# A change to a kernel

A Trainium2 kernel in raw Bass for eight cores. Each change is traced through the code before it is run; then its result is given, and at the end why.

## The inputs

From the reference program:

~~~python
D_MODEL = 1024
BATCH = 16
SEQ = 2048
DEPTH = 1
D_MIX = D_MODEL
D_CONV = D_MIX // 2
CONV_WIDTH = 31
D_POOL = D_MIX - D_CONV
POOL_WINDOWS = (2, 4, 8, 16)
POOL_GROUPS = len(POOL_WINDOWS)
POOL_GROUP_DIM = D_POOL // POOL_GROUPS
D_IN = 2 * D_CONV + D_POOL
N_MEM = 256
XATTN_HEADS = 4
XATTN_HEAD_DIM = D_MODEL // XATTN_HEADS
D_FF = 2816
FFN_CONV_WIDTH = 3
EPS = 1e-6
def setup_inputs(seed: int = 0) -> dict:
    key = jax.random.key(seed)
    ks = jax.random.split(key, 24)
    f32 = jnp.float32
    def nrm(k, shape, scale):
        return jax.random.normal(k, shape, f32) * scale
    def gain(k, shape):
        return 1.0 + 0.05 * jax.random.normal(k, shape, f32)
    L = DEPTH
    return {
        "x": jax.random.normal(ks[0], (BATCH, SEQ, D_MODEL), f32),
        "mem": jax.random.normal(ks[1], (BATCH, N_MEM, D_MODEL), f32),
        "norm_mix_g": gain(ks[2], (L, D_MODEL)),
        "w_in": nrm(ks[3], (L, D_MODEL, D_IN), D_MODEL ** -0.5),
        "conv_dw_w": nrm(ks[4], (L, CONV_WIDTH, D_CONV), CONV_WIDTH ** -0.5),
        "conv_dw_b": nrm(ks[5], (L, D_CONV), 0.02),
        "conv_ln_g": gain(ks[6], (L, D_CONV)),
        "conv_ln_b": nrm(ks[7], (L, D_CONV), 0.02),
        "pool_w": nrm(ks[8], (L, POOL_GROUPS, POOL_GROUP_DIM, POOL_GROUP_DIM), POOL_GROUP_DIM ** -0.5),
        "pool_scale": gain(ks[9], (L, D_POOL)),
        "w_out": nrm(ks[10], (L, D_MIX, D_MODEL), D_MIX ** -0.5),
        "norm_xattn_g": gain(ks[11], (L, D_MODEL)),
        "norm_mem_g": gain(ks[12], (L, D_MODEL)),
        "w_q": nrm(ks[13], (L, D_MODEL, D_MODEL), D_MODEL ** -0.5),
        "w_kv": nrm(ks[14], (L, D_MODEL, 2 * D_MODEL), D_MODEL ** -0.5),
        "w_o": nrm(ks[15], (L, D_MODEL, D_MODEL), D_MODEL ** -0.5),
        "norm_ffn_g": gain(ks[16], (L, D_MODEL)),
        "w_up": nrm(ks[17], (L, D_MODEL, 2 * D_FF), D_MODEL ** -0.5),
        "ffn_dw_w": nrm(ks[18], (L, FFN_CONV_WIDTH, 2 * D_FF), FFN_CONV_WIDTH ** -0.5),
        "ffn_dw_b": nrm(ks[19], (L, 2 * D_FF), 0.02),
        "w_down": nrm(ks[20], (L, D_FF, D_MODEL), D_FF ** -0.5),
        "norm_final_g": gain(ks[21], (D_MODEL,)),
    }
~~~

## The kernel

This version passes the check below. Parts that the changes do not touch are left out, as marked.

~~~python
import numpy as np
from contextlib import ExitStack
import concourse.bass as bass
import concourse.mybir as mybir
from concourse.bass_utils import run_bass_kernel_spmd
F32 = mybir.dt.float32
BF16 = mybir.dt.bfloat16
I32 = mybir.dt.int32
AF = mybir.ActivationFunctionType
ALU = mybir.AluOpType
AX = mybir.AxisListType
NCORES = 8
NSEQ = 2
D = 1024
KD = 8
SEQ = 2048
BT = 512
NB = NSEQ * SEQ // BT
BPS = SEQ // BT
NTILE = NB * 4
NMEM = 256
DFF = 2816
NFF = DFF // 128
CW = 31
NJ = 9
EPS = 1e-6
WRING = 6
NA = 4
DOWN_AT = (1, 4, 7, 10, 13, 16, 19, 21)
T3_AT = (8, 11, 14, 17)
V_GMIX, V_GX, V_GMEM, V_GFFN = 0, 8, 16, 24
V_CB, V_LNG, V_LNB, V_PSC = 32, 48, 64, 80
V_FW = 84
V_FB = V_FW + 44 * 3
V_CW = V_FB + 44
V_N = V_CW + 16 * NJ * 4
class Sig:
    def __init__(self, sem, table, first):
        self.sem = sem
        self.n = 0
        self.table = table
        self.first = first
    def ev(self, key, by=1):
        self.n += by
        self.table[key] = self.n
        return self.sem, by
    def at(self, key):
        return self.sem, (self.table.get(key, 1) if self.first else self.table[key])
def build_program():
    tables = {}
    emit_program(tables, True)
    return emit_program(tables, False)
def emit_program(tables, first):
    nc = bass.Bass("TRN2", target_bir_lowering=False)
    dx = nc.dram_tensor("x", [NSEQ, SEQ, D], F32, kind="ExternalInput").ap()
    dmem = nc.dram_tensor("mem", [NSEQ, NMEM, D], F32, kind="ExternalInput").ap()
    dvec = nc.dram_tensor("vecs", [128, V_N], F32, kind="ExternalInput").ap()
    dgfin = nc.dram_tensor("gfinb", [128, D], F32, kind="ExternalInput").ap()
    dw_in = nc.dram_tensor("w_in", [128, 12, KD, 128], F32, kind="ExternalInput").ap()
    dpoolw = nc.dram_tensor("pool_w", [128, 4, 128], F32, kind="ExternalInput").ap()
    dw_out = nc.dram_tensor("w_out", [128, KD, D], F32, kind="ExternalInput").ap()
    dw_qt = nc.dram_tensor("w_qt", [128, KD, D], F32, kind="ExternalInput").ap()
    dw_k = nc.dram_tensor("w_k", [128, KD, D], F32, kind="ExternalInput").ap()
    dw_v = nc.dram_tensor("w_v", [128, KD, D], F32, kind="ExternalInput").ap()
    dw_o = nc.dram_tensor("w_o", [128, KD, D], F32, kind="ExternalInput").ap()
    dw_up = nc.dram_tensor("w_up", [NFF * 128, 2 * D], F32, kind="ExternalInput").ap()
    dw_down = nc.dram_tensor("w_down", [128, NFF, D], F32, kind="ExternalInput").ap()
    dx1 = nc.dram_tensor("x1", [NSEQ, SEQ, D], F32, kind="Internal").ap()
    dx2 = nc.dram_tensor("x2", [NSEQ, SEQ, D], F32, kind="Internal").ap()
    dwub = nc.dram_tensor("wub", [NFF * 128, 2 * D], BF16, kind="Internal").ap()
    dwb = [nc.dram_tensor("wb%d" % i, [128, KD, D], BF16, kind="Internal").ap() for i in range(4)]
    dout = nc.dram_tensor("out", [NSEQ, SEQ, D], F32, kind="ExternalOutput").ap()
    with ExitStack() as st:
# ... lines 74 to 76 left out
        def alloc(shape, dt, at):
            sz = 2 if dt == BF16 else 4
            for s_ in shape[1:]:
                sz *= s_
            off = at[0]
            at[0] += (sz + 31) // 32 * 32
            assert at[0] <= top, ("SBUF overflow", at[0] - top)
            nalloc[0] += 1
            return nc.alloc_sbuf_tensor_at("t%d" % nalloc[0], list(shape), dt, offset=off)
# ... lines 86 to 92 left out
        poolw = alloc([128, 4, 128], BF16, cur)
# ... lines 94 to 112 left out
        xin = alloc([128, 4, D], F32, o)
# ... lines 114 to 121 left out
        Z = alloc([128, 2, 16, 136], BF16, o)
        o = [F0]
        w_out = alloc([128, KD, D], BF16, o)
        xr = alloc([128, 4, D], F32, o)
# ... lines 126 to 135 left out
        KT = alloc([128, KD, BT], BF16, o)
        A = alloc([128, 2, KD, D], BF16, o)
        assert o[0] <= C0
        VW = alloc([128, 2, KD, D], BF16, [E0])
# ... lines 140 to 142 left out
        VT = alloc([128, KD, BT], BF16, o)
# ... lines 144 to 162 left out
        P = alloc([128, 2, 4, NMEM], BF16, o)
        PT = alloc([128, 2, KD, 128], BF16, o)
# ... lines 165 to 167 left out
        ptb = [st.enter_context(nc.psum_tensor("ptb%d" % i, [128, 1024], BF16)) for i in range(2)]
        pmb = [st.enter_context(nc.psum_tensor("pmb%d" % i, [128, 512], F32)) for i in range(6)]
        def sig(name):
            return Sig(st.enter_context(nc.semaphore("s_" + name)), tables.setdefault(name, {}), first)
        cst, cwd, cwv, dgx = sig("cst"), sig("cwd"), sig("cwv"), sig("dgx")
        d_vec, d_gain, d_pw, d_gf = sig("d_vec"), sig("d_gain"), sig("d_pw"), sig("d_gf")
        d_win = [sig("d_win%d" % i) for i in range(6)]
        d_wout, d_wk, d_wqt, d_wv, d_wo, d_wdn = sig("d_wout"), sig("d_wk"), sig("d_wqt"), sig("d_wv"), sig("d_wo"), sig("d_wdn")
        d_wub = [sig("d_wub%d" % i) for i in range(4)]
        d_wb = [sig("d_wb%d" % i) for i in range(4)]
        d_xin = [sig("d_xin%d" % i) for i in range(4)]
        d_xr = [sig("d_xr%d" % i) for i in range(4)]
        d_st = [sig("d_st%d" % i) for i in range(4)]
# ... lines 181 to 184 left out
        nr, sq, rv, hn, tr, te = sig("nr"), sig("sq"), sig("rv"), sig("hn"), sig("tr"), sig("te")
        m_gate, th_, m_val, glu, m_pool, ucp = sig("m_gate"), sig("th"), sig("m_val"), sig("glu"), sig("m_pool"), sig("ucp")
# ... lines 187 to 193 left out
        PB = {}
        TB = {}
        def vcol(c0, n=1):
            return vecs[:, c0:c0 + n]
        def rcol(ph, t):
            return ("mix", "att", "ffn", "fin").index(ph) * 32 + t if ph != "mem" else 128 + t
        def ahead(t):
            return ("att", t) if t < NTILE else ("ffn", t - NTILE)
        def mix_rows(d, b, i):
            r0 = (b % BPS) * BT
            return d[b // BPS, r0:r0 + BT, :].rearrange("(m p) n -> p m n", p=4)[i]
        def rows(d, t):
            r0 = (t % (SEQ // 128)) * 128
            return d[t // (SEQ // 128), r0:r0 + 128, :]
        def tensor(e):
# ... lines 209 to 211 left out
            def bank(key, sg, done):
                i = ring[0] % 6
                ring[0] += 1
                if i in hold:
                    e.wait_ge(*hold[i][0].at(hold[i][1]))
                hold[i] = (sg, done)
                PB[key] = pmb[i]
                return pmb[i]
            def tbank(key, sg):
                i = ring[1] % 2
                ring[1] += 1
                if i in thold:
                    e.wait_ge(*thold[i][0].at(thold[i][1]))
                thold[i] = (sg, key)
                TB[key] = ptb[i]
                return ptb[i]
            def mms(out, pairs):
                n = len(pairs)
                for i, (l, r) in enumerate(pairs):
                    ins = e.matmul(out, lhsT=l, rhs=r, start=(i == 0), stop=(i == n - 1))
                return ins
            def transposes(ph, t):
                key = (ph, t)
                e.wait_ge(*hn.at(key))
                tb = tbank(key, te)
                for k in range(KD):
                    ins = e.transpose(out=tb[:, k * 128:(k + 1) * 128], in_=hb[:, t % 2, k * 128:(k + 1) * 128], identity=ident[:])
                ins.then_inc(*tr.ev(key))
            def stage1(b):
                e.wait_ge(*te.at(("mix", b * 4 + 3)))
                h = hT[:, b % 2]
                for c in range(4):
# ... lines 244 to 247 left out
                    bk = bank(("val", b, c), glu, (b, c))
                    mms(bk[:], [(w_in[:, 2 * c + 1, k, :], h[:, k, :]) for k in range(KD)]).then_inc(*m_val.ev((b, c)))
                for g in range(4):
                    if b == 0 and g % 2 == 0:
# ... lines 252 to 256 left out
            def poolproj(b):
                if b == 0:
                    e.wait_ge(*d_pw.at(0))
                for g in range(4):
                    e.wait_ge(*pled.at((b, g)))
                    bk = bank(("pp", b, g), psc, (b, g))
                    mms(bk[:], [(poolw[:, g, :], plT[b % 2][:, g, :])]).then_inc(*m_pp.ev((b, g)))
            def conv(b):
                if b == 0:
# ... lines 266 to 277 left out
            def stat(b):
                e.wait_ge(*lred.at((b, 1)))
                bk = bank(("stat", b), lsm, (b, 2))
                e.matmul(bk[:, 0:256], lhsT=blk[:], rhs=lsum[:].rearrange("p a m -> p (a m)"), start=True, stop=True).then_inc(*m_stat.ev(b))
            def wout(b, g):
                if g == 0:
                    if b == 0:
                        e.wait_ge(*d_wout.at(0))
                    e.wait_ge(*psc.at((b, 3)))
                    e.wait_ge(*d_y.at(b))
                i, hf = g // 2, g % 2
                bk = bank(("wout", b, g), xw, (b, g))
                mms(bk[:], [(yT[:, k, i * 128:(i + 1) * 128], w_out[:, k, hf * 512:(hf + 1) * 512]) for k in range(KD)]).then_inc(*m_wout.ev((b, g)))
            def keys(b):
                e.wait_ge(*te.at(("mem", 3)))
                e.wait_ge(*d_wk.at(0))
                for c in range(KD):
                    bk = bank(("k", c), kted if c % 2 else kte, c)
                    mms(bk[:], [(wk[:, k, c * 128:(c + 1) * 128], memT[:, k, :]) for k in range(KD)]).then_inc(*m_k.ev(c))
                    if c == KD - 2:
                        stat(b)
            def fold_q():
                e.wait_ge(*d_wqt.at(0))
                for h in range(4):
                    e.wait_ge(*kte.at(2 * h))
                    e.wait_ge(*kted.at(2 * h + 1))
                    for k in range(KD):
                        bk = bank(("a", h, k), ated if k % 2 else ate, (h, k))
                        mms(bk[:], [(wqt[:, 2 * h + cc, k * 128:(k + 1) * 128], KT[:, 2 * h + cc, :]) for cc in range(2)]).then_inc(*m_a.ev((h, k)))
            def values():
                e.wait_ge(*d_wv.at(0))
                for c in range(KD):
                    bk = bank(("vt", c), vted if c % 2 else vte, c)
                    mms(bk[:], [(wv[:, k, c * 128:(c + 1) * 128], memT[:, k, :]) for k in range(KD)]).then_inc(*m_vt.ev(c))
            def fold_o(s):
                e.wait_ge(*d_wo.at(0))
                e.wait_ge(*vte.at(6))
                e.wait_ge(*vted.at(7))
                for kk in range(KD):
                    h, kc = kk // 2, kk % 2
                    for hf in range(2):
                        bk = bank(("vw", s, kk, hf), vwed if hf else vwe, (s, kk))
                        mms(bk[:], [(VT[:, 2 * h + cc, s * 256 + kc * 128:s * 256 + (kc + 1) * 128], wo[:, 2 * h + cc, hf * 512:(hf + 1) * 512])
                                    for cc in range(2)]).then_inc(*m_vw.ev((s, kk, hf)))
            def scores(t):
                b, i = t // 4, t % 4
                s = b // BPS
                if t == 0:
                    e.wait_ge(*ate.at((3, 6)))
                    e.wait_ge(*ated.at((3, 7)))
                e.wait_ge(*te.at(("att", t)))
                for hf in range(2):
                    bk = bank(("s", t, hf), pex, (t, 2 * hf + 1))
                    mms(bk[:], [(hT2[:, b % 2, k, i * 128:(i + 1) * 128], A[:, s, k, hf * 512:(hf + 1) * 512]) for k in range(KD)]).then_inc(*m_s.ev((t, hf)))
            def probs_t(t):
                e.wait_ge(*psl.at(t))
                tb = tbank(("pt", t), pte)
                for kk in range(KD):
                    h, kc = kk // 2, kk % 2
                    ins = e.transpose(out=tb[:, kk * 128:(kk + 1) * 128], in_=P[:, t % 2, h, kc * 128:(kc + 1) * 128], identity=ident[:])
                ins.then_inc(*m_pt.ev(t))
            def att_out(t):
                s = t // (NTILE // 2)
                if t == 0:
                    e.wait_ge(*vwe.at((1, 7)))
                    e.wait_ge(*vwed.at((1, 7)))
                e.wait_ge(*pte.at(("pt", t)))
                for hf in range(2):
                    bk = bank(("o", t, hf), xo, (t, hf))
                    mms(bk[:], [(PT[:, t % 2, kk, :], VW[:, s, kk, hf * 512:(hf + 1) * 512]) for kk in range(KD)]).then_inc(*m_o.ev((t, hf)))
            def up(b, j):
                n = b * NFF + j
                e.wait_ge(*d_wup[n % WRING].at(n))
                for xi in range(2):
                    bk = bank(("up", b, j, xi), fc2, (b, j, xi))
                    mms(bk[:], [(wup[n % WRING][:, k, xi, :], hT2[:, b % 2, k, :]) for k in range(KD)]).then_inc(*m_up.ev((b, j, xi)))
            def down(b, g):
                if g == 0:
                    if b == 0:
                        e.wait_ge(*d_wdn.at(0))
                    e.wait_ge(*fgt.at((b, NFF - 1)))
                i, hf = g // 2, g % 2
                bk = bank(("dn", b, g), xd, (b, g))
                mms(bk[:], [(actT[b % 2][:, j, i * 128:(i + 1) * 128], wdn[:, j, hf * 512:(hf + 1) * 512]) for j in range(NFF)]).then_inc(*m_dn.ev((b, g)))
# ... lines 362 to 410 left out
        def scalar(e):
            hblast = {}
            jklast = []
            def square(ph, t, src):
                c = rcol(ph, t)
                if jklast:
                    e.wait_ge(*sq.at(jklast.pop()))
                e.activation(out=jk[:], in_=src, func=AF.Square, scale=1.0 / 32.0, accum_out=ssb[:, c:c + 1]).then_inc(*sq.ev((ph, t)))
                jklast.append((ph, t))
            def normed(ph, t, src):
                c = rcol(ph, t)
                e.wait_ge(*rv.at((ph, t)))
                if t % 2 in hblast:
                    e.wait_ge(*tr.at(hblast[t % 2]))
                e.activation(out=hb[:, t % 2, :], in_=src, func=AF.Copy, scale=rstd[:, c:c + 1]).then_inc(*hn.ev((ph, t)))
                hblast[t % 2] = (ph, t)
            def tanh(b, c):
                if c >= 2 or b:
                    e.wait_ge(*glu.at((b, c - 2) if c >= 2 else (b - 1, c + 2)))
                e.wait_ge(*m_gate.at((b, c)))
                e.activation(out=th[:, c % 2, :], in_=PB["gate", b, c][:], func=AF.Tanh, scale=0.5).then_inc(*th_.ev((b, c)))
            def upool(b, g):
                e.wait_ge(*m_pool.at((b, g)))
                if b:
                    e.wait_ge(*pled.at((b - 1, g)))
                    e.wait_ge(*uhal.at(b))
                e.copy(out=upT[:, g, :, 4:132], in_=PB["pool", b, g][:].rearrange("p (a m) -> p a m", a=4)).then_inc(*ucp.ev((b, g)))
            def conv_sq(b, h):
                e.wait_ge(*hc_.at((b, 2 * h + 1)))
                if b:
                    e.wait_ge(*lred.at((b - 1, 1)))
                e.activation(out=hsq[:, 8 * h:8 * h + 8, :], in_=hc[:, 8 * h:8 * h + 8, :], func=AF.Square).then_inc(*hsq_.ev((b, h)))
            def pscale(b):
                if b:
                    e.wait_ge(*m_wout.at((b - 1, 7)))
                for g in range(4):
                    e.wait_ge(*m_pp.at((b, g)))
                    e.activation(out=yT[:, 4 + g, :], in_=PB["pp", b, g][:], func=AF.Copy, scale=vcol(V_PSC + g)).then_inc(*psc.ev((b, g)))
            def silu(b, h):
                if b and h == 0:
                    e.wait_ge(*d_y.at(b - 1))
                e.wait_ge(*lap2.at((b, h)))
                for ct in range(8 * h, 8 * h + 8):
                    ins = e.activation(out=ysl[:, ct, :], in_=hc[:, ct, :], func=AF.Silu, scale=vcol(V_LNG + ct), bias=vcol(V_LNB + ct))
                    if ct % 4 == 3:
                        ins.then_inc(*yln.ev((b, ct // 4)))
            def exps(t):
                for h in range(4):
                    if h == 0:
                        e.wait_ge(*sneg.at(t))
                        if t >= 2:
                            e.wait_ge(*m_pt.at(t - 2))
                        if t >= 4:
                            e.wait_ge(*srec.at(t - 4))
                    e.activation(out=P[:, t % 2, h, :], in_=PB["s", t, h // 2][:, (h % 2) * 256:(h % 2) * 256 + 256], func=AF.Exp,
                                 bias=smx[:, t % 4, h:h + 1], accum_out=ssm[:, t % 4, h:h + 1]).then_inc(*pex.ev((t, h)))
            def probs_out(t):
                e.wait_ge(*m_pt.at(t))
                if t >= 2:
                    e.wait_ge(*m_o.at((t - 2, 1)))
                e.copy(out=PT[:, t % 2].rearrange("p k q -> p (k q)"), in_=TB["pt", t][:]).then_inc(*pte.ev(("pt", t)))
# ... lines 472 to 476 left out
                    e.wait_ge(*fgt.at(((n - NA) // NFF, (n - NA) % NFF)))
                e.wait_ge(*m_up.at((b, j, xi)))
                if b % BPS != BPS - 1:
                    if b % BPS:
                        e.wait_ge(*fhe.at((b - 1, j // (NFF // 2))))
                    e.copy(out=fH[:, xi, j, :], in_=bk[:, 510:512]).then_inc(*fhs.ev((b, ch)))
                e.activation(out=aGV[n % NA][:, xi, :], in_=bk[:], func=AF.Identity, scale=vcol(V_FW + ch * 3 + 2),
                             bias=vcol(V_FB + ch)).then_inc(*fa.ev((b, j, xi)))
            def gate_silu(n):
                b, j = n // NFF, n % NFF
                e.wait_ge(*fc2.at((b, j, 0)))
                e.activation(out=aGV[n % NA][:, 0, :], in_=aGV[n % NA][:, 0, :], func=AF.Silu).then_inc(*fsi.ev((b, j)))
            for t in range(8):
                e.wait_ge(*d_xin[t % 4].at(("mix", t)))
                square("mix", t, xin[:, t % 4, :])
                if 1 <= t <= 3:
                    normed("mix", t - 1, xin[:, t - 1, :])
                if t == 3:
                    normed("mix", 3, xin[:, 3, :])
            e.wait_ge(*d_gain.at(0))
            e.wait_ge(*d_vec.at(0))
            for it in range(NB):
                for c in range(4):
                    tanh(it, c)
                    if it >= 2 and c in (1, 2):
                        silu(it - 2, c - 1)
                for g in range(4):
                    if it + 1 < NB:
                        normed("mix", (it + 1) * 4 + g, xin[:, g, :])
                    upool(it, g)
                if it >= 1:
                    conv_sq(it - 1, 0)
                    conv_sq(it - 1, 1)
                for i in range(4):
                    if it + 2 < NB:
                        e.wait_ge(*d_xin[i].at(("mix", (it + 2) * 4 + i)))
                        square("mix", (it + 2) * 4 + i, xin[:, i, :])
                    elif it + 2 == NB:
                        e.wait_ge(*d_xin[i].at(("mem", i)))
                        square("mem", i, xin[:, i, :])
                if it >= 1:
                    pscale(it - 1)
            for i in range(4):
                normed("mem", i, xin[:, i, :])
            silu(NB - 2, 0)
            silu(NB - 2, 1)
            conv_sq(NB - 1, 0)
            conv_sq(NB - 1, 1)
            for c in range(0, KD, 2):
                e.wait_ge(*m_k.at(c))
                e.copy(out=KT[:, c, :], in_=PB["k", c][:]).then_inc(*kte.ev(c))
            silu(NB - 1, 0)
# ... lines 529 to 539 left out
            for s in range(2):
# ... lines 541 to 543 left out
                if s == 0:
                    for t in range(5):
                        e.wait_ge(*d_xb[t].at(("att", t)))
                        square("att", t, xb[:, t, :])
                    for t in range(4):
                        normed("att", t, xb[:, t, :])
            for t in range(NTILE):
                exps(t)
                if t + 4 < NTILE + 4:
                    normed(*ahead(t + 4), xb[:, (t + 4) % 8, :])
                if t + 5 < NTILE + 4:
                    e.wait_ge(*d_xb[(t + 5) % 8].at(ahead(t + 5)))
                    square(*ahead(t + 5), xb[:, (t + 5) % 8, :])
                probs_out(t)
            for b in range(NB):
                for j in range(NFF):
# ... lines 560 to 564 left out
                    if b + 1 < NB:
                        if j in (2, 3, 4, 5):
                            t = (b + 1) * 4 + j - 2
                            e.wait_ge(*d_xb[t % 4].at(("ffn", t)))
                            square("ffn", t, xb[:, t % 4, :])
                        if j + 1 in T3_AT:
                            t = (b + 1) * 4 + T3_AT.index(j + 1)
                            normed("ffn", t, xb[:, t % 4, :])
                    if b and j in DOWN_AT and DOWN_AT.index(j) % 2:
                        i = DOWN_AT.index(j) // 2
                        e.wait_ge(*xd.at((b - 1, 2 * i + 1)))
                        square("fin", (b - 1) * 4 + i, xb[:, 4 + i, :])
            gate_silu(NB * NFF - 1)
            for i in range(4):
                e.wait_ge(*xd.at((NB - 1, 2 * i + 1)))
                square("fin", (NB - 1) * 4 + i, xb[:, 4 + i, :])
        def vector(e):
            def rsqrt(key, x, y, t):
# ... lines 583 to 597 left out
                return ins
            def root(ph, t0, n):
                c = rcol(ph, t0)
                e.wait_ge(*sq.at((ph, t0 + n - 1)))
                rsqrt((ph, t0), ssb[:, c:c + n], rstd[:, c:c + n], nrt[:, c:c + n]).then_inc(*rv.ev((ph, t0)))
                for i in range(1, n):
                    rv.table[ph, t0 + i] = rv.table[ph, t0]
            def evict(ph, t, dst, gcol):
                e.wait_ge(*tr.at((ph, t)))
                src = TB[ph, t][:].rearrange("p (k t) -> p k t", k=KD)
                if gcol is None:
                    e.tensor_copy(dst, src).then_inc(*te.ev((ph, t)))
                else:
                    e.tensor_tensor(out=dst, in0=src, in1=vecs[:, gcol:gcol + KD].unsqueeze(2).to_broadcast([128, KD, 128]),
                                    op=ALU.mult).then_inc(*te.ev((ph, t)))
            def table(ct):
                e.tensor_tensor(out=convw[:, ct], in0=mask.unsqueeze(1).to_broadcast([128, NJ * 4, 32]),
                                in1=vcol(V_CW + ct * NJ * 4, NJ * 4).unsqueeze(2).to_broadcast([128, NJ * 4, 32]),
                                op=ALU.mult).then_inc(*cwv.ev(ct if ct < 15 else "all"))
            def glu_out(b, c):
                e.wait_ge(*th_.at((b, c)))
                e.wait_ge(*m_val.at((b, c)))
                if b and c == 0:
                    e.wait_ge(*d_Z[(b - 1) % 2].at(b - 1))
                e.scalar_tensor_tensor(out=glT[:, c, :], in0=th[:, c % 2, :], scalar=1.0, in1=PB["val", b, c][:],
                                       op0=ALU.add, op1=ALU.mult).then_inc(*glu.ev((b, c)))
            def conv_out(b, q):
                e.wait_ge(*m_conv.at((b, q)))
                if b:
                    e.wait_ge(*yln.at((b - 1, q)))
                e.tensor_tensor(out=hc[:, q * 4:q * 4 + 4, :], in0=PB["conv", b, q][:].rearrange("p (k m) -> p k m", k=4),
                                in1=vcol(V_CB + q * 4, 4).unsqueeze(2).to_broadcast([128, 4, 128]), op=ALU.add).then_inc(*hc_.ev((b, q)))
            def reduce(b, a):
                if a == 0:
                    e.wait_ge(*hc_.at((b, 3)))
                    if b:
                        e.wait_ge(*m_stat.at(b - 1))
                else:
                    e.wait_ge(*hsq_.at((b, 1)))
                src = hsq if a else hc
                e.tensor_reduce(out=lsum[:, a, :], in_=src[:].rearrange("p c m -> p m c"), axis=AX.X, op=ALU.add).then_inc(*lred.ev((b, a)))
# ... lines 639 to 652 left out
            def lnapply(b, h):
                v = hc[:, 8 * h:8 * h + 8, :]
                e.tensor_tensor(out=v, in0=v, in1=lst[:, 0, :].unsqueeze(1).to_broadcast([128, 8, 128]), op=ALU.subtract).then_inc(*lap.ev((b, h)))
                e.wait_ge(*lap.at((b, h)))
                e.wait_ge(*lsm.at((b, 3)))
                e.tensor_tensor(out=v, in0=v, in1=lst[:, 2, :].unsqueeze(1).to_broadcast([128, 8, 128]), op=ALU.mult).then_inc(*lap2.ev((b, h)))
            def add(sg, done, key, dst):
                e.wait_ge(*sg.at(key[1:]))
                e.tensor_tensor(out=dst, in0=PB[key][:], in1=dst, op=ALU.add).then_inc(*done.ev(key[1:]))
            def wout_add(b, g):
                i, hf = g // 2, g % 2
                if hf == 0:
                    e.wait_ge(*d_xr[i].at((b, i)))
                add(m_wout, xw, ("wout", b, g), xr[:, i, hf * 512:(hf + 1) * 512])
            def softmax(t):
                for hf in range(2):
                    e.wait_ge(*m_s.at((t, hf)))
                    if t >= 4 and hf == 0:
                        e.wait_ge(*pex.at((t - 4, 3)))
                    e.tensor_reduce(out=smx[:, t % 4, 2 * hf:2 * hf + 2], in_=PB["s", t, hf][:].rearrange("p (h n) -> p h n", h=2),
                                    axis=AX.X, op=ALU.max, negate=True).then_inc(*(sneg if hf else smax).ev(t))
            def probs_scale(t):
                e.wait_ge(*pex.at((t, 3)))
                e.reciprocal(out=ssm[:, t % 4, :], in_=ssm[:, t % 4, :]).then_inc(*srec.ev(t))
                e.wait_ge(*srec.at(t))
                for h in range(4):
                    ins = e.tensor_scalar(out=P[:, t % 2, h, :], in0=P[:, t % 2, h, :], scalar1=ssm[:, t % 4, h:h + 1], scalar2=None, op0=ALU.mult)
                ins.then_inc(*psl.ev(t))
            def att_add(t):
                for hf in range(2):
                    add(m_o, xo, ("o", t, hf), xb[:, t % 8, hf * 512:(hf + 1) * 512])
            def taps(b, j, xi):
# ... lines 685 to 689 left out
                if b % BPS:
                    e.wait_ge(*fed.at(key))
                else:
                    e.wait_ge(*fa.at(key))
                e.scalar_tensor_tensor(out=a[:, 1:512], in0=bk[:, 0:511], scalar=vcol(V_FW + ch * 3 + 1), in1=a[:, 1:512],
# ... lines 695 to 698 left out
            def down_add(b, g):
                i, hf = g // 2, g % 2
                if hf == 0:
                    e.wait_ge(*d_xb[4 + i].at(("res", b * 4 + i)))
                add(m_dn, xd, ("dn", b, g), xb[:, 4 + i, hf * 512:(hf + 1) * 512])
            def final(b, i):
                t = b * 4 + i
                if t == 0:
                    e.wait_ge(*d_gf.at(0))
                e.wait_ge(*rv.at(("fin", t)))
                c = rcol("fin", t)
                e.scalar_tensor_tensor(out=xb[:, 4 + i, :], in0=xb[:, 4 + i, :], scalar=rstd[:, c:c + 1], in1=gfinb[:],
                                       op0=ALU.mult, op1=ALU.mult).then_inc(*fin.ev((b, i)))
            for i in range(4):
                root("mix", i, 1)
                if i == 0:
                    e.wait_ge(*d_gain.at(0))
                    e.wait_ge(*cst.at("mask"))
                else:
                    evict("mix", i - 1, hT[:, 0, :, (i - 1) * 128:i * 128], V_GMIX)
            evict("mix", 3, hT[:, 0, :, 384:512], V_GMIX)
            e.tensor_scalar(out=gx16[:], in0=vcol(V_GX, KD), scalar1=1.0 / 16.0, scalar2=None, op0=ALU.mult).then_inc(*dgx.ev(0))
            e.wait_ge(*d_vec.at(0))
            for it in range(NB):
                for c in range(4):
                    glu_out(it, c)
                    if it == 0:
                        table(8 + 2 * c)
                        table(9 + 2 * c)
                    if c == 1:
                        if it + 1 < NB:
                            root("mix", (it + 1) * 4, 4)
                        else:
                            root("mem", 0, 4)
                if it + 1 < NB:
                    for i in range(4):
                        evict("mix", (it + 1) * 4 + i, hT[:, (it + 1) % 2, :, i * 128:(i + 1) * 128], V_GMIX)
                if it >= 1:
                    for q in range(4):
                        conv_out(it - 1, q)
                    reduce(it - 1, 0)
                for g in range(8):
# ... lines 741 to 750 left out
            for i in range(4):
                evict("mem", i, memT[:, :, i * 128:(i + 1) * 128], V_GMEM)
            for q in range(4):
                conv_out(NB - 1, q)
# ... lines 755 to 788 left out
            for t in range(NTILE):
# ... lines 790 to 794 left out
                if t + 4 < NTILE + 4:
                    b, i = ((t + 4) // 4) % NB, t % 4
                    evict(*ahead(t + 4), hT2[:, b % 2, :, i * 128:(i + 1) * 128], V_GFFN if t + 4 >= NTILE else None)
                if t + 5 < NTILE + 4:
                    root(*ahead(t + 5), 1)
# ... lines 800 to 829 left out
        def gpsimd(e):
            def tree(b):
                for g in range(4):
                    w = 2 << g
                    u = upT[:, g]
                    e.wait_ge(*ucp.at((b, g)))
                    if g == 0:
                        e.wait_ge(*uhal.at(b))
                    if g or b:
                        e.wait_ge(*pled.at((b, g - 1) if g else (b - 1, 3)))
                    a, z = tmp[:, 0], tmp[:, 1]
                    e.tensor_tensor(out=a[:, 1:4, :], in0=u[:, 1:4, :], in1=u[:, 0:3, :], op=ALU.add)
                    e.tensor_tensor(out=a[:, 0, 1:132], in0=u[:, 0, 1:132], in1=u[:, 3, 0:131], op=ALU.add).then_inc(*ptree.ev((b, g, 0)))
                    e.wait_ge(*ptree.at((b, g, 0)))
                    if g >= 1:
                        e.tensor_tensor(out=z[:, 2:4, 1:132], in0=a[:, 2:4, 1:132], in1=a[:, 0:2, 1:132], op=ALU.add)
                        e.tensor_tensor(out=z[:, 0:2, 1:132], in0=a[:, 0:2, 1:132], in1=a[:, 2:4, 0:131], op=ALU.add).then_inc(*ptree.ev((b, g, 1)))
                        e.wait_ge(*ptree.at((b, g, 1)))
                        a, z = z, a
                    for lvl in range(2, g + 1):
                        sh = lvl - 1
                        lo = 1 << (lvl - 1)
                        e.tensor_tensor(out=z[:, :, lo:132], in0=a[:, :, lo:132], in1=a[:, :, lo - sh:132 - sh], op=ALU.add).then_inc(*ptree.ev((b, g, lvl)))
                        e.wait_ge(*ptree.at((b, g, lvl)))
                        a, z = z, a
                    head = 4 if b % BPS == 0 else 0
                    e.tensor_scalar(out=z[:, :, 4 + head:132], in0=a[:, :, 4 + head:132], scalar1=1.0 / w, scalar2=None, op0=ALU.mult)
                    if head:
                        e.tensor_tensor(out=z[:, :, 4:8], in0=a[:, :, 4:8], in1=invc[:, g], op=ALU.mult)
                    e.engine_nop().then_inc(*ptree.ev((b, g, "mean")))
                    e.wait_ge(*ptree.at((b, g, "mean")))
                    if b >= 2:
                        e.wait_ge(*m_pp.at((b - 2, g)))
                    e.tensor_tensor(out=plT[b % 2][:, g, :].rearrange("p (a m) -> p a m", a=4), in0=z[:, :, 4:132], in1=u[:, :, 4:132],
                                    op=ALU.subtract).then_inc(*pled.ev((b, g)))
                if b + 1 < NB and (b + 1) % BPS:
                    e.wait_ge(*pled.at((b, 3)))
                    e.tensor_copy(upT[:, :, :, 0:4], upT[:, :, :, 128:132]).then_inc(*uhal.ev(b + 1))
                elif b + 1 < NB:
                    e.wait_ge(*pled.at((b, 3)))
                    e.memset(upT[:, :, :, 0:4], 0.0).then_inc(*uhal.ev(b + 1))
            def halo(b):
                if b >= 2:
                    e.wait_ge(*m_conv.at((b - 2, 3)))
                if b % BPS == 0:
                    e.memset(Z[:, b % 2, :, 0:8], 0.0).then_inc(*zhal.ev(b))
                else:
                    e.wait_ge(*d_Z[(b - 1) % 2].at(b - 1))
                    e.tensor_copy(Z[:, b % 2, :, 0:8], Z[:, (b - 1) % 2, :, 128:136]).then_inc(*zhal.ev(b))
            def halo_taps(b, part):
# ... lines 880 to 887 left out
                if b or part:
                    e.wait_ge(*fhe.at((b, 0) if part else (b - 1 - (b % BPS == 0), 1)))
                e.tensor_tensor(out=hE1[:], in0=hl[:, :, :, 1], in1=w[:, :, :, 1], op=ALU.mult)
                e.tensor_tensor(out=o[:, :, :, 0], in0=hl[:, :, :, 0], in1=w[:, :, :, 0], op=ALU.mult).then_inc(*htp.ev((b, part)))
# ... lines 892 to 894 left out
            def halo_add(b, j, xi):
                a = aGV[(b * NFF + j) % NA][:, xi, 0:2]
                e.wait_ge(*fa.at((b, j, xi)))
                e.wait_ge(*fhe.at((b - 1, j // (NFF // 2))))
                e.tensor_tensor(out=a, in0=a, in1=hE[:, b % 2, xi, j, :], op=ALU.add).then_inc(*fed.ev((b, j, xi)))
            def gate_mul(n):
                b, j = n // NFF, n % NFF
                if b >= 2 and j == 0:
                    e.wait_ge(*m_dn.at((b - 2, 7)))
                e.wait_ge(*fc2.at((b, j, 1)))
                e.wait_ge(*fsi.at((b, j)))
                e.tensor_tensor(out=actT[b % 2][:, j, :], in0=aGV[n % NA][:, 0, :], in1=aGV[n % NA][:, 1, :], op=ALU.mult).then_inc(*fgt.ev((b, j)))
            def cast_wup(i):
                e.dma_start(out=dwub[i * 704:(i + 1) * 704], in_=dw_up[i * 704:(i + 1) * 704]).then_inc(*d_wub[i].ev(0, 16))
            def load_win(i):
                e.dma_start(out=w_in[:, 2 * i:2 * i + 2], in_=dw_in[:, 2 * i:2 * i + 2]).then_inc(*d_win[i].ev(0, 16))
# ... lines 911 to 920 left out
            for p in range(4):
                e.memset(blk[p * 32:(p + 1) * 32, p * 32:(p + 1) * 32], 1.0 / 512.0).then_inc(*cst.ev(("blk", p) if p < 3 else "all"))
                e.wait_ge(*cst.at(("blk", p) if p < 3 else "all"))
            load_win(2)
            e.tensor_tensor(out=mask, in0=identf[:, 0:32], in1=identf[:, 32:64], op=ALU.add).then_inc(*cst.ev("m0"))
            e.wait_ge(*cst.at("m0"))
            e.tensor_tensor(out=mask, in0=mask, in1=identf[:, 64:96], op=ALU.add).then_inc(*cst.ev("m1"))
            e.wait_ge(*cst.at("m1"))
            e.tensor_tensor(out=mask, in0=mask, in1=identf[:, 96:128], op=ALU.add).then_inc(*cst.ev("m2"))
            e.wait_ge(*cst.at("m2"))
            e.tensor_scalar(out=mask, in0=mask, scalar1=0.5, scalar2=None, op0=ALU.mult).then_inc(*cst.ev("mask"))
            for i in range(3, 6):
                load_win(i)
            e.wait_ge(*cst.at("mask"))
            e.wait_ge(*rv.at(("mix", 3)))
            e.dma_start(out=poolw[:], in_=dpoolw).then_inc(*d_pw.ev(0, 16))
            e.dma_start(out=w_out[:], in_=dw_out).then_inc(*d_wout.ev(0, 16))
            e.wait_ge(*d_vec.at(0))
            for ct in range(8):
                e.tensor_tensor(out=convw[:, ct], in0=mask.unsqueeze(1).to_broadcast([128, NJ * 4, 32]),
                                in1=vcol(V_CW + ct * NJ * 4, NJ * 4).unsqueeze(2).to_broadcast([128, NJ * 4, 32]),
                                op=ALU.mult).then_inc(*cwd.ev(ct if ct < 7 else "all"))
            e.memset(upT[:, :, :, 0:4], 0.0).then_inc(*uhal.ev(0))
            for g in range(4):
                w = 2 << g
                e.memset(invc[:, g], 1.0 / w).then_inc(*cst.ev(("invc", g)))
                e.wait_ge(*cst.at(("invc", g)))
                for t in range(w - 1):
                    ins = e.memset(invc[:, g, t % 4, t // 4:t // 4 + 1], 1.0 / (t + 1))
                ins.then_inc(*cst.ev(("head", g)))
            e.wait_ge(*cst.at(("head", 3)))
            e.wait_ge(*cwv.at("all"))
            e.wait_ge(*cwd.at("all"))
            for it in range(NB):
                tree(it)
                halo(it)
                if 1 <= it <= 4:
                    src = (dw_k, dw_qt, dw_v, dw_o)[it - 1]
                    e.dma_start(out=dwb[it - 1], in_=src).then_inc(*d_wb[it - 1].ev(0, 16))
                elif it in (5, 6):
                    cast_wup(it - 5)
            e.wait_ge(*m_vw.at((1, 7, 1)))
            e.dma_start(out=wdn[:], in_=dw_down).then_inc(*d_wdn.ev(0, 16))
            e.wait_ge(*xo.at((6, 1)))
            cast_wup(2)
            e.wait_ge(*xo.at((14, 1)))
# ... lines 967 to 977 left out
        def sync(e):
            def shuffle_z(b):
                e.wait_ge(*glu.at((b, 3)))
                if b >= 2:
                    e.wait_ge(*m_conv.at((b - 2, 3)))
                    e.wait_ge(*zhal.at(b - 1))
                for p in range(4):
                    for q in range(4):
                        e.dma_start(out=Z[p * 32:(p + 1) * 32, b % 2, q * 4:(q + 1) * 4, 8:136],
                                    in_=glT[q * 32:(q + 1) * 32, :, p * 128:(p + 1) * 128]).then_inc(*d_Z[b % 2].ev(b, 16))
            def shuffle_y(b):
                e.wait_ge(*yln.at((b, 3)))
                if b:
                    e.wait_ge(*m_wout.at((b - 1, 7)))
                for p in range(4):
                    for q in range(4):
                        e.dma_start(out=yT[q * 32:(q + 1) * 32, 0:4, p * 128:(p + 1) * 128],
                                    in_=ysl[p * 32:(p + 1) * 32, q * 4:(q + 1) * 4, :]).then_inc(*d_y.ev(b, 16))
            def load_mix(b, i):
                e.dma_start(out=xin[:, i, :], in_=mix_rows(dx, b, i)).then_inc(*d_xin[i].ev(("mix", b * 4 + i), 16))
            def load_wup(n):
                j = n % NFF
                if n < NFF:
                    e.wait_ge(*d_wub[j * 128 // 704].at(0))
                    e.wait_ge(*d_wub[(j * 128 + 127) // 704].at(0))
                e.dma_start(out=wup[n % WRING][:].rearrange("p k x c -> p (k x c)"), in_=dwub[j * 128:(j + 1) * 128]).then_inc(*d_wup[n % WRING].ev(n, 16))
            def load_att(t):
                if t >= 8:
                    e.wait_ge(*d_sb[t % 8].at(t - 8))
                for i in range(4):
                    if t % 4 == 0:
                        e.wait_ge(*d_st[i].at((t // 4, i)))
                e.dma_start(out=xb[:, t % 8, :], in_=rows(dx1, t)).then_inc(*d_xb[t % 8].ev(("att", t), 16))
            def load_ffn(t):
                e.wait_ge(*d_sb[t % 8].at(t))
                if t >= 4:
                    e.wait_ge(*hn.at(("ffn", t - 4)))
                else:
                    e.wait_ge(*d_sb[t].at(NTILE - 8 + t))
                e.dma_start(out=xb[:, t % 4, :], in_=rows(dx2, t)).then_inc(*d_xb[t % 4].ev(("ffn", t), 16))
            def load_res(b, i):
                e.wait_ge(*d_sb[4 + i].at(("out", b - 1) if b else 28 + i))
                e.dma_start(out=xb[:, 4 + i, :], in_=rows(dx2, b * 4 + i)).then_inc(*d_xb[4 + i].ev(("res", b * 4 + i), 16))
            def store_out(b, i):
                e.wait_ge(*fin.at((b, i)))
                e.dma_start(out=rows(dout, b * 4 + i), in_=xb[:, 4 + i, :]).then_inc(*d_sb[4 + i].ev(("out", b), 16))
            load_mix(0, 0)
            e.dma_start(out=vecs[:, 0:V_FW], in_=dvec[:, 0:V_FW]).then_inc(*d_gain.ev(0, 16))
            for i in range(1, 4):
                load_mix(0, i)
            e.dma_start(out=vecs[:, V_FW:V_N], in_=dvec[:, V_FW:V_N]).then_inc(*d_vec.ev(0, 16))
            for i in range(4):
                e.wait_ge(*hn.at(("mix", i)))
                load_mix(1, i)
            for it in range(NB + 2):
                if it == NB:
                    e.wait_ge(*m_pool.at((NB - 1, 3)))
                    e.wait_ge(*d_wb[0].at(0))
                    e.dma_start(out=wk[:], in_=dwb[0]).then_inc(*d_wk.ev(0, 16))
                    e.wait_ge(*d_wb[1].at(0))
                    e.dma_start(out=wqt[:], in_=dwb[1]).then_inc(*d_wqt.ev(0, 16))
                if it >= 2:
                    shuffle_y(it - 2)
                if it < NB:
                    shuffle_z(it)
                if it == NB:
                    e.wait_ge(*m_conv.at((NB - 1, 3)))
                    e.wait_ge(*d_wb[2].at(0))
                    e.dma_start(out=wv[:], in_=dwb[2]).then_inc(*d_wv.ev(0, 16))
                    e.wait_ge(*d_wb[3].at(0))
                    e.dma_start(out=wo[:], in_=dwb[3]).then_inc(*d_wo.ev(0, 16))
                for i in range(4):
                    if it + 2 < NB:
                        e.wait_ge(*hn.at(("mix", (it + 1) * 4 + i)))
                        load_mix(it + 2, i)
                    elif it + 2 == NB:
                        e.wait_ge(*hn.at(("mix", (NB - 1) * 4 + i)))
                        e.dma_start(out=xin[:, i, :], in_=dmem[i // 2, (i % 2) * 128:(i % 2) * 128 + 128, :]).then_inc(*d_xin[i].ev(("mem", i), 16))
                if it >= 2:
                    for i in range(4):
                        e.wait_ge(*xw.at((it - 2, 2 * i + 1)))
                        e.dma_start(out=mix_rows(dx1, it - 2, i), in_=xr[:, i, :]).then_inc(*d_st[i].ev((it - 2, i), 16))
                if 1 <= it <= NB:
                    for i in range(4):
                        if it >= 2:
                            e.wait_ge(*d_st[i].at((it - 2, i)))
                        e.dma_start(out=xr[:, i, :], in_=mix_rows(dx, it - 1, i)).then_inc(*d_xr[i].ev((it - 1, i), 16))
            e.wait_ge(*m_wout.at((NB - 1, 7)))
            for t in range(8):
                if t >= 4:
                    e.wait_ge(*d_st[t - 4].at((NB - 1, t - 4)))
                load_att(t)
            e.wait_ge(*m_a.at((3, 7)))
            e.wait_ge(*m_vt.at(7))
            e.wait_ge(*m_pp.at((NB - 1, 3)))
            for n in range(WRING):
                load_wup(n)
            for t in range(NTILE):
                e.wait_ge(*xo.at((t, 1)))
                e.dma_start(out=rows(dx2, t), in_=xb[:, t % 8, :]).then_inc(*d_sb[t % 8].ev(t, 16))
                if t + 8 < NTILE:
                    load_att(t + 8)
                elif t + 8 < NTILE + 4:
                    load_ffn(t + 8 - NTILE)
            e.wait_ge(*m_pt.at(NTILE - 1))
# ... lines 1083 to 1120 left out
    def fm(v, n):
        return np.asarray(v, np.float32).reshape(n, 128).T
    def quarters(v):
        a = np.asarray(v, np.float32).reshape(4, 4, 32).transpose(2, 1, 0).reshape(32, 16)
        return np.concatenate([a] * 4, axis=0)
    def rows128(w):
        w = np.asarray(w, np.float32)
        return f(w.reshape(-1, 128, w.shape[1]).transpose(1, 0, 2))
# ... lines 1129 to 1165 left out
    mem = np.asarray(inputs["mem"], np.float32)
# ... lines 1167 to 1178 left out
~~~

## The check

Each version is built for the chip and then run in the instruction-level simulator with its race detector on. The run must end, and the outputs must be finite and agree with the reference within bounds. A version can fail by a data race, a semaphore race, a deadlock, NaN or inf, wrong values, a read of memory that it has not written, or a refusal by the build. The simulator fills memory that was never written with NaN and refuses most reads of bytes that still belong to an earlier tile.

## Change 1, to the kernel above

~~~diff
--- before.py
+++ after.py
@@ -486,13 +486,29 @@
                 b, j = n // NFF, n % NFF
                 e.wait_ge(*fc2.at((b, j, 0)))
                 e.activation(out=aGV[n % NA][:, 0, :], in_=aGV[n % NA][:, 0, :], func=AF.Silu).then_inc(*fsi.ev((b, j)))
-            for t in range(8):
-                e.wait_ge(*d_xin[t % 4].at(("mix", t)))
-                square("mix", t, xin[:, t % 4, :])
-                if 1 <= t <= 3:
+            def load_next(b, i):
+                if b < NB:
+                    e.wait_ge(*hn.at(("mix", b * 4 - 4 + i)))
+                    e.dma_start(out=xin[:, i, :], in_=mix_rows(dx, b, i)).then_inc(*d_xin[i].ev(("mix", b * 4 + i), 16))
+                elif b == NB:
+                    e.wait_ge(*hn.at(("mix", NB * 4 - 4 + i)))
+                    e.dma_start(out=xin[:, i, :], in_=dmem[i // 2, (i % 2) * 128:(i % 2) * 128 + 128, :]).then_inc(*d_xin[i].ev(("mem", i), 16))
+            def squares(b):
+                for i in range(4):
+                    t = b * 4 + i if b < NB else i
+                    ph = "mix" if b < NB else "mem"
+                    e.wait_ge(*d_xin[i].at((ph, t)))
+                    square(ph, t, xin[:, i, :])
+            for i in range(4):
+                e.dma_start(out=xin[:, i, :], in_=mix_rows(dx, 0, i)).then_inc(*d_xin[i].ev(("mix", i), 16))
+            for t in range(4):
+                e.wait_ge(*d_xin[t].at(("mix", t)))
+                square("mix", t, xin[:, t, :])
+                if t:
                     normed("mix", t - 1, xin[:, t - 1, :])
-                if t == 3:
-                    normed("mix", 3, xin[:, 3, :])
+                    load_next(1, t - 1)
+            normed("mix", 3, xin[:, 3, :])
+            load_next(1, 3)
             e.wait_ge(*d_gain.at(0))
             e.wait_ge(*d_vec.at(0))
             for it in range(NB):
@@ -500,20 +516,16 @@
                     tanh(it, c)
                     if it >= 2 and c in (1, 2):
                         silu(it - 2, c - 1)
+                    if c == 2:
+                        squares(it + 1)
                 for g in range(4):
                     if it + 1 < NB:
                         normed("mix", (it + 1) * 4 + g, xin[:, g, :])
+                        load_next(it + 2, g)
                     upool(it, g)
                 if it >= 1:
                     conv_sq(it - 1, 0)
                     conv_sq(it - 1, 1)
-                for i in range(4):
-                    if it + 2 < NB:
-                        e.wait_ge(*d_xin[i].at(("mix", (it + 2) * 4 + i)))
-                        square("mix", (it + 2) * 4 + i, xin[:, i, :])
-                    elif it + 2 == NB:
-                        e.wait_ge(*d_xin[i].at(("mem", i)))
-                        square("mem", i, xin[:, i, :])
                 if it >= 1:
                     pscale(it - 1)
             for i in range(4):
@@ -725,7 +737,7 @@
                     if it == 0:
                         table(8 + 2 * c)
                         table(9 + 2 * c)
-                    if c == 1:
+                    if c == 2:
                         if it + 1 < NB:
                             root("mix", (it + 1) * 4, 4)
                         else:
@@ -933,8 +945,6 @@
                 load_win(i)
             e.wait_ge(*cst.at("mask"))
             e.wait_ge(*rv.at(("mix", 3)))
-            e.dma_start(out=poolw[:], in_=dpoolw).then_inc(*d_pw.ev(0, 16))
-            e.dma_start(out=w_out[:], in_=dw_out).then_inc(*d_wout.ev(0, 16))
             e.wait_ge(*d_vec.at(0))
             for ct in range(8):
                 e.tensor_tensor(out=convw[:, ct], in0=mask.unsqueeze(1).to_broadcast([128, NJ * 4, 32]),
@@ -951,6 +961,9 @@
             e.wait_ge(*cst.at(("head", 3)))
             e.wait_ge(*cwv.at("all"))
             e.wait_ge(*cwd.at("all"))
+            e.dma_start(out=poolw[:], in_=dpoolw).then_inc(*d_pw.ev(0, 16))
+            e.wait_ge(*m_val.at((0, 3)))
+            e.dma_start(out=w_out[:], in_=dw_out).then_inc(*d_wout.ev(0, 16))
             for it in range(NB):
                 tree(it)
                 halo(it)
@@ -993,8 +1006,6 @@
                     for q in range(4):
                         e.dma_start(out=yT[q * 32:(q + 1) * 32, 0:4, p * 128:(p + 1) * 128],
                                     in_=ysl[p * 32:(p + 1) * 32, q * 4:(q + 1) * 4, :]).then_inc(*d_y.ev(b, 16))
-            def load_mix(b, i):
-                e.dma_start(out=xin[:, i, :], in_=mix_rows(dx, b, i)).then_inc(*d_xin[i].ev(("mix", b * 4 + i), 16))
             def load_wup(n):
                 j = n % NFF
                 if n < NFF:
@@ -1021,14 +1032,8 @@
             def store_out(b, i):
                 e.wait_ge(*fin.at((b, i)))
                 e.dma_start(out=rows(dout, b * 4 + i), in_=xb[:, 4 + i, :]).then_inc(*d_sb[4 + i].ev(("out", b), 16))
-            load_mix(0, 0)
             e.dma_start(out=vecs[:, 0:V_FW], in_=dvec[:, 0:V_FW]).then_inc(*d_gain.ev(0, 16))
-            for i in range(1, 4):
-                load_mix(0, i)
             e.dma_start(out=vecs[:, V_FW:V_N], in_=dvec[:, V_FW:V_N]).then_inc(*d_vec.ev(0, 16))
-            for i in range(4):
-                e.wait_ge(*hn.at(("mix", i)))
-                load_mix(1, i)
             for it in range(NB + 2):
                 if it == NB:
                     e.wait_ge(*m_pool.at((NB - 1, 3)))
@@ -1037,6 +1042,10 @@
                     e.wait_ge(*d_wb[1].at(0))
                     e.dma_start(out=wqt[:], in_=dwb[1]).then_inc(*d_wqt.ev(0, 16))
                 if it >= 2:
+                    for i in range(4):
+                        if it >= 3:
+                            e.wait_ge(*d_st[i].at((it - 3, i)))
+                        e.dma_start(out=xr[:, i, :], in_=mix_rows(dx, it - 2, i)).then_inc(*d_xr[i].ev((it - 2, i), 16))
                     shuffle_y(it - 2)
                 if it < NB:
                     shuffle_z(it)
@@ -1046,22 +1055,10 @@
                     e.dma_start(out=wv[:], in_=dwb[2]).then_inc(*d_wv.ev(0, 16))
                     e.wait_ge(*d_wb[3].at(0))
                     e.dma_start(out=wo[:], in_=dwb[3]).then_inc(*d_wo.ev(0, 16))
-                for i in range(4):
-                    if it + 2 < NB:
-                        e.wait_ge(*hn.at(("mix", (it + 1) * 4 + i)))
-                        load_mix(it + 2, i)
-                    elif it + 2 == NB:
-                        e.wait_ge(*hn.at(("mix", (NB - 1) * 4 + i)))
-                        e.dma_start(out=xin[:, i, :], in_=dmem[i // 2, (i % 2) * 128:(i % 2) * 128 + 128, :]).then_inc(*d_xin[i].ev(("mem", i), 16))
                 if it >= 2:
                     for i in range(4):
                         e.wait_ge(*xw.at((it - 2, 2 * i + 1)))
                         e.dma_start(out=mix_rows(dx1, it - 2, i), in_=xr[:, i, :]).then_inc(*d_st[i].ev((it - 2, i), 16))
-                if 1 <= it <= NB:
-                    for i in range(4):
-                        if it >= 2:
-                            e.wait_ge(*d_st[i].at((it - 2, i)))
-                        e.dma_start(out=xr[:, i, :], in_=mix_rows(dx, it - 1, i)).then_inc(*d_xr[i].ev((it - 1, i), 16))
             e.wait_ge(*m_wout.at((NB - 1, 7)))
             for t in range(8):
                 if t >= 4:
~~~

### Trace

1. The hunks in order.
 - Scalar prologue: `load_next` and `squares` are new. Scalar now issues all `xin` DMAs on `d_xin[i]`, and the first eight squares become four.
 - Scalar loop: `squares(it + 1)` runs at `c == 2`, `load_next(it + 2, g)` follows each `normed`, and the trailing squares block goes.
 - Vector: `root("mix", (it+1)*4, 4)` or `root("mem", 0, 4)` moves from `c == 1` to `c == 2`.
 - Gpsimd: the `poolw` and `w_out` DMAs move after `cwv`/`cwd` "all", and `w_out` also waits for `m_val (0, 3)`.
 - Sync: `load_mix` and its calls go, and so do the mem loads. The `xr` load moves from iteration b+1 (after the stores) to iteration b+2 (before `shuffle_y`).

2. Prologue on Scalar. Four DMAs fill `xin[:, 0..3]`; each `d_xin[i]` reaches 16. Loop t=0: wait 16, square 0. t=1: square 1, `normed("mix", 0)` waits `rv`, then `load_next(1, 0)` takes `b < NB` and waits `hn (mix, 0)`, since 1*4-4+0 = 0. The DMA then overwrites `xin[:, 0]` and brings `d_xin[0]` to 32 under key (mix, 4). t=2 and t=3 do the same for slots 1 and 2, and the tail does slot 3.
 Is the square's read of the slot finished by then? `normed` waits `rv`, which Vector's `root` raises only after `sq`, and `hn` is raised on completion of the last read. The overwrite is ordered by completion, not by queue position.

3. Can the prologue stall? Vector does root 0, waits for the mask, then root 1 (needs square 1, issued before normed 0). `evict 0` needs `tr 0`, hence normed 0, hence `rv 0`, which is done. Root 2 needs square 2, which follows normed 0 and `load_next(1, 0)`; that wait is for Scalar's own earlier instruction. Normed 2 waits `tr (mix, 0)`, and normed 3 waits `tr (mix, 1)`; neither transpose waits for a later tile. It drains.

4. Loop, it=0. tanh(0,0), tanh(0,1), tanh(0,2) (waits `glu (0, 0)`), then `squares(1)` waits `d_xin[i]` at 32 for t=4..7, issued in the prologue. Then tanh(0,3) waits `glu (0, 1)`.
 Vector: glu_out 0, 1, 2, then root waits `sq (mix, 7)`.
 Could root at c==2 hold back a glu that Scalar needs before the squares? The squares come after tanh 2, which needs only `glu (0, 0)`; Vector issues that two trips before root. Tanh 3 needs `glu (0, 1)`, also before root. There is no cycle.

5. Same trip, group loop. `normed (mix, 4+g)` waits `rv`; `load_next(2, g)` waits `hn (mix, 4+g)` and loads keys (mix, 8+g), `d_xin` to 48. Middle trip it=3: `squares(4)` reads keys 16..19, loaded by `load_next(4, g)` at it=2. At it≥2 the silus at c=1 and c=2 stand before the squares; they wait `lap2` of block it-2, with no dependence on the moved root of block it+1 in the printed lines (`lnstat` is partly left out).

6. The end, NB=8. it=6: `load_next(8, g)` takes `b == NB`, waits `hn (mix, 28+g)` and loads mem under ("mem", g). it=7: `squares(8)` uses ph "mem", t=i, so key ("mem", i) matches; Vector's else branch roots mem at c==2. `it + 1 < NB` is false, so `load_next(9)` is never called. After the loop `normed("mem", i)` finds `rv`. Every `d_xin` key waited on is made by an `ev`.

7. `d_xin` as a shared semaphore: could a wait be met by other increments? Each slot has at most one DMA in flight, since the next is issued after `hn` of the previous contents, which follows the wait for the previous count. The Trainium skill's warning concerns two in-flight DMAs on one semaphore; that does not arise here. Issuing from ACT is an HWDGE path, a plain f32 to f32 copy, which the skill permits.

8. Scratch `jk`: each square pops `jklast` and waits the previous `sq`. Moving the squares keeps the chain. `ssb` columns differ by t, and `root` reads four after the last `sq`.

9. Gpsimd. `poolw` first read: `poolproj(0)` waits `d_pw`. Its DMA now follows `cwv` "all", raised by table(15) on Vector at it=0, c=3, after glu_out(0,3). Then `m_val (0, 3)` must come. It needs `w_in` (all six `load_win` are issued earlier), `te (mix, 3)`, and banks freed by tanh and glu. None needs `tree(0)` or `halo(0)`, which come after. `glu_out(0, 0)` skips the `d_Z` wait for b=0. So gpsimd cannot wait on itself. `w_out` is first read in `wout(0, 0)`, which waits `d_wout`. Both writes only move later, and their semaphores have one increment each.

10. Sync, `xr`. it=2: load b=0, no wait, into `xr`. it=3: waits `d_st[i] (0, i)`, stored at the end of it=2, then loads b=1. Last, it=9: waits `d_st (6, i)`, loads b=7 and later stores it. So b runs 0..7, all eight.
 Does `wout_add(b)` on Vector deadlock on the later load? `wout(b, 0)` already waits `d_y (b)`, which sync issues right after this load, so sync had to get this far anyway. The added wait is for a store issued in the preceding trip, after `xw (it-3)`. At it=8 the wk wait, `m_pool (7, 3)`, also stood before `shuffle_y`.

11. Waits removed from sync: `hn (mix, ...)`. Which later sync accesses leaned on them? `shuffle_z` waits `glu`, and `m_conv`, `zhal` for b≥2. The `wk` write waits `m_pool (7, 3)`, whose stage1 waited `te (mix, 31)`, hence `hn`. `load_att` waits `m_wout (7, 7)`; `stat(7)` sits inside `keys`, which waits `te (mem, 3)`, and its result feeds that `wout` through the normalisation, so the mem rows were read before. Slots 4..7 additionally wait `d_st (7, ·)`, after the moved `xr` load in program order.

12. Left out: the PE schedule, part of the Vector loop and part of the allocations. The diff leaves those lines unaltered, and the printed dependencies settle each moved access.

13. Weighing. No fault was met. The riskiest new access is the Scalar-issued overwrite of `xin[:, g]` just after its own reads; `e.wait_ge(*hn.at(("mix", b * 4 - 4 + i)))` closes it. The second is the later `xr` load, closed by `d_st (it-3, i)` before it and `d_xr` after it. The forecast is a pass, with the remaining doubt in the unprinted PE order.

Verdict before the run: it passes the check (chance of passing: 87 in 100).

### Result

The version passed the check. It also gave the right result on a Trainium2 chip.

## Why change 1 passed

A near version deadlocked:

~~~text
DeadlockException: Deadlock detected!
simulate(): machine quiescent with 5 timeline(s) still parked — deadlock:
  Core 0: ACT waits for an instruction of its own.
  Core 0: ACT is stuck at I-10624 (EventSemaphore, just before kernel.py:418): s_d_xin0 (Sem128) is 16 and must be >= 144. ACT I-10632 (DMACopy, kernel.py:492) would add 16, but comes 8 instructions after this wait, on the same engine; 7 more instructions would add to it.
[cut]
~~~

From that version to this one:

~~~diff
--- before.py
+++ after.py
@@ -500,4 +500,6 @@
                     e.wait_ge(*d_xin[i].at((ph, t)))
                     square(ph, t, xin[:, i, :])
+            for i in range(4):
+                e.dma_start(out=xin[:, i, :], in_=mix_rows(dx, 0, i)).then_inc(*d_xin[i].ev(("mix", i), 16))
             for t in range(4):
                 e.wait_ge(*d_xin[t].at(("mix", t)))
@@ -1005,6 +1007,4 @@
                         e.dma_start(out=yT[q * 32:(q + 1) * 32, 0:4, p * 128:(p + 1) * 128],
                                     in_=ysl[p * 32:(p + 1) * 32, q * 4:(q + 1) * 4, :]).then_inc(*d_y.ev(b, 16))
-            def load_mix(b, i):
-                e.dma_start(out=xin[:, i, :], in_=mix_rows(dx, b, i)).then_inc(*d_xin[i].ev(("mix", b * 4 + i), 16))
             def load_wup(n):
                 j = n % NFF
@@ -1033,8 +1033,5 @@
                 e.wait_ge(*fin.at((b, i)))
                 e.dma_start(out=rows(dout, b * 4 + i), in_=xb[:, 4 + i, :]).then_inc(*d_sb[4 + i].ev(("out", b), 16))
-            load_mix(0, 0)
             e.dma_start(out=vecs[:, 0:V_FW], in_=dvec[:, 0:V_FW]).then_inc(*d_gain.ev(0, 16))
-            for i in range(1, 4):
-                load_mix(0, i)
             e.dma_start(out=vecs[:, V_FW:V_N], in_=dvec[:, V_FW:V_N]).then_inc(*d_vec.ev(0, 16))
             for it in range(NB + 2):
~~~

The easiest place to break was the numbering of `d_xin[i]`. `Sig.ev` gives each key a running count in the order the code emits the increments, not the order they run, and `at` waits for that count. That rule comes from the code.

The version that passed emits all `d_xin` increments on Scalar, in the order they execute. `for i in range(4):` with `mix_rows(dx, 0, i)` comes first and makes ("mix", i) 16. `load_next(1, i)` then makes ("mix", 4+i) 32, and so on up to ("mem", i) at 144. Each later overwrite waits for `hn`.

The near version left the first loads in `load_mix`, called on the sync queue, while `load_next` was on Scalar. The message fits Scalar being emitted before sync: its eight loads per slot (blocks 1 to 7 and mem) took 16 to 128, so ("mix", 0) became 144. At run time sync's load brought `s_d_xin0` to 16. Scalar's first wait, for 144, stood before its own DMACopy I-10632 and the 7 more: 16 + 8 × 16 = 144. ACT therefore waited for itself.

In the kernel before the change, sync issued every `xin` load, so both orders agreed. The near version on a chip: not run.

The trace in hindsight. Steps 2, 5 and 6 decide it: the counts 16, 32 and 48 recount correctly, and the mem loads end at 144. They hold because every `ev` on `d_xin` is now emitted by Scalar in execution order. The trace uses those counts without testing how `Sig` assigns them, so the risk the near version hit is met only in part; step 7 looks at DMAs in flight instead.

Steps 9 and 11 rest partly on left-out lines: the gate half of `stage1`, the place where `keys` is called, and the addresses of `wk` and `w_out`. Step 12 admits the unprinted PE order. The simulator pass settles those doubts for the simulator, and the correct result on a Trainium2 chip shows that run was right. No second fault was named.

To carry over. When DMA loads that share a counted semaphore move to another queue, check that the builder numbers the increments in the order they will execute; here `Sig` counts in emission order, so splitting one semaphore's loads over two engine functions changed the value waited for.
